# A change to a kernel

A Trainium2 kernel in raw Bass. Each change is traced through the code before it is run; then its result is given, and at the end why.

## The inputs

From the reference program:

~~~python
D_MODEL = 1024
BATCH = 1
SEQ = 256
DEPTH = 2
DEC_BATCH = 8
DEC_SEQ = 4
PAST_LEN = 1024
PAGE_SIZE = 128
N_HEADS = 8
N_KV = 2
HEAD_DIM = 64
GROUP = N_HEADS // N_KV
CMP_LEN = 32
CMP_STRIDE = 16
SEL_BLOCK = 64
N_SEL = 16
WINDOW = 512
Q_BLOCK = 128
ROPE_THETA = 10000.0
SSM_HEADS = 8
SSM_HEAD_DIM = 64
SSM_INNER = SSM_HEADS * SSM_HEAD_DIM
SSM_GROUPS = 2
SSM_STATE = 64
SSM_CONV = 4
SSM_CONV_DIM = SSM_INNER + 2 * SSM_GROUPS * SSM_STATE
SSM_CHUNK = 128
SC_DIM = 512
SC_WIDTH = 3
N_BRANCH = 3
BRANCH_DIM = 512
D_FF = 2816
N_EXPERTS = 8
TOP_K = 2
D_FF_EXPERT = 3584
N_DENSE = (DEPTH + 1) // 2
N_MOE = DEPTH // 2
EPS = 1e-6
NEG_INF = -1e30
FORCED_SCORE = 1e4
Q_DIM = N_HEADS * HEAD_DIM
KV_DIM = N_KV * HEAD_DIM
SPLITS = (Q_DIM, 6 * KV_DIM, 3 * N_HEADS, SSM_INNER, SSM_CONV_DIM, SSM_HEADS, SC_DIM, SC_DIM, SC_DIM, N_BRANCH * D_MODEL)
IN_DIM = sum(SPLITS)
kernel_name = 'nsa_ssd_shortconv_gated_hybrid_step'
~~~

The reference program's inputs, by name, type and shape:

~~~text
x_prompt: float32 [1, 256, 1024]
x_sample: float32 [8, 4, 1024]
cache_nsa_pages: float32 [2, 80, 128, 4, 2, 64]
cache_nsa_window: float32 [2, 8, 512, 2, 2, 64]
state_ssm: float32 [2, 8, 8, 64, 64]
state_ssm_conv: float32 [2, 8, 3, 768]
state_shortconv: float32 [2, 8, 2, 512]
page_table: int32 [8, 8]
norm_mix: float32 [2, 1024]
w_in: float32 [2, 1024, 7200]
q_norm: float32 [2, 64]
k_norm: float32 [2, 3, 64]
w_cmp: float32 [2, 2, 32, 64, 64]
ssm_conv_w: float32 [2, 4, 768]
ssm_conv_b: float32 [2, 768]
ssm_dt_bias: float32 [2, 8]
ssm_a_log: float32 [2, 8]
ssm_d: float32 [2, 8]
ssm_norm: float32 [2, 512]
sc_conv_w: float32 [2, 3, 512]
w_branch: float32 [2, 3, 512, 1024]
w_out: float32 [2, 1024, 1024]
norm_ffn: float32 [2, 1024]
ffn_w_gate: float32 [1, 1024, 2816]
ffn_w_up: float32 [1, 1024, 2816]
ffn_w_down: float32 [1, 2816, 1024]
moe_router: float32 [1, 1024, 8]
moe_w_gate: float32 [1, 8, 1024, 3584]
moe_w_up: float32 [1, 8, 1024, 3584]
moe_w_down: float32 [1, 8, 3584, 1024]
~~~

## The kernel

This version passes the check below. Parts that the changes do not touch are left out, as marked.

~~~python
import math
from contextlib import ExitStack
import numpy as np
import concourse.bass as bass
from concourse import mybir
D, DEPTH = 1024, 2
TP, NB, TD = 256, 8, 4
TS = NB * TD
T = TP + TS
PAST, PAGE, WIN = 1024, 128, 512
NPG = PAST // PAGE
NH, NKV, HD, GRP = 8, 2, 64, 4
STRIDE, NCS, NCP = 16, 63, 15
SEL, NMID = 64, 14
SSMI, SSMN, XBC, SC = 512, 64, 768, 512
FF, FE, NE = 2816, 3584, 8
EPS, NEG = 1e-6, -1e30
P = 128
KD = D // P
HALF = NB // 2
BPS = 16
RING = 6
MARKS = 32
SLOTF = BPS * P
NQKV, NREST = 10, 22
NCMPB = 64
MIX_BLOCKS = NQKV * KD + 2 * NCMPB + NREST * KD + 3 * KD * KD + 12 * KD + KD * KD
NFD, NFE = FF // P, FE // P
FFN_BLOCKS = NFD * 3 * KD
EXP_BLOCKS = NFE * 3 * KD
PRE_SLOTS = (2 * MIX_BLOCKS + FFN_BLOCKS) // BPS
EXP_SLOTS = EXP_BLOCKS // BPS
N_SLOTS = PRE_SLOTS + NE * EXP_SLOTS
assert (MIX_BLOCKS % BPS, FFN_BLOCKS % BPS, EXP_BLOCKS % BPS, EXP_SLOTS % RING) == (0, 0, 0, 0)
TILES = [(0, 128), (128, 128), (256, 32)]
NCHUNK = 3
def constants():
    c = {}
    eye = np.eye(P, dtype=np.float32)
    i = np.arange(P)
    c["ident"] = eye
    c["ones"] = np.ones((P, P), np.float32)
    c["head_ones"] = (i[:, None] // HD == i[None, :] // HD).astype(np.float32)
    rot = np.zeros((P, P), np.float32)
    for m in range(P):
        if m % HD < HD // 2:
            rot[m + HD // 2, m] = -1.0
        else:
            rot[m - HD // 2, m] = 1.0
    c["rot"] = rot
    row_b, row_g, row_r, row_t = i // 32, i // 16 % 2, i // 4 % 4, i % 4
    grp = row_b * 8 + row_g * 4 + row_t
    c["group_sum"] = (grp[:, None] == grp[None, :]).astype(np.float32)
    half = HD // 2
    inv = np.exp(np.float32(-math.log(10000.0)) * np.arange(half, dtype=np.float32) / np.float32(half)).astype(np.float32)
    pos = np.concatenate([np.arange(TP), PAST + np.tile(np.arange(TD), NB)]).astype(np.float32)
    ang = (pos[None, :] * inv[i % half][:, None]).astype(np.float32)
    c["cos"], c["sin"] = np.cos(ang).astype(np.float32), np.sin(ang).astype(np.float32)
    c["causal0"] = np.where(i[None, :] <= i[:, None], 0, NEG).astype(np.float32)
    c["causal1"] = np.where(np.arange(TP)[None, :] <= i[:, None] + P, 0, NEG).astype(np.float32)
    end = np.arange(NCP) * STRIDE + 31
    qp = i[:, None] + P * np.arange(2)[None, :]
    vis = end[None, None, :] <= qp[:, :, None]
    c["cmp_mask"] = np.where(vis, 0, NEG).astype(np.float32).reshape(P, -1)
    c["cmp_any"] = vis.any(-1).astype(np.float32)
    tb, tt = np.arange(TS) // TD, np.arange(TS) % TD
    new = [np.where((tb[None, :] == (row_b + HALF * h)[:, None]) & (tt[None, :] <= row_t[:, None]), 0, NEG) for h in range(2)]
    c["new_mask"] = np.concatenate(new, 1).astype(np.float32)
    c["win_mask"] = np.where(np.arange(TD)[None, :] > row_t[:, None], 0, NEG).astype(np.float32)
    c["blk_idx"] = np.broadcast_to(np.arange(1, NMID + 1, dtype=np.float32), (P, NMID))
    c["upto0"] = (i[:, None] <= i[None, :]).astype(np.float32)
    c["decay_mask0"] = ((1 - c["upto0"]) * NEG).astype(np.float32)
    same = tb[:, None] == tb[None, :]
    up = np.zeros((P, TS), np.float32)
    up[:TS] = same & (tt[:, None] <= tt[None, :])
    c["upto2"] = up
    c["decay_mask2"] = ((1 - up) * NEG).astype(np.float32)
    sb = np.zeros((P, TS), np.float32)
    sb[:TS] = same
    c["same2"] = sb
    bc = np.zeros((P, NB), np.float32)
    bc[:TS] = tb[:, None] == np.arange(NB)[None, :]
    c["in_batch"] = bc
    c["exp_rank"] = np.broadcast_to(NE - np.arange(NE, dtype=np.float32), (P, NE))
    sel = np.zeros((P, 12, P), np.float32)
    for br in range(3):
        for r in range(GRP):
            for g in range(NKV):
                sel[(g * GRP + r) * 3 + br, br * GRP + r, g * HD:(g + 1) * HD] = 1
    c["gate_sel"] = sel.reshape(P, -1)
    se = np.zeros((P, NE, P), np.float32)
    for e in range(NE):
        se[e, e] = 1
    c["exp_sel"] = se.reshape(P, -1)
    c["eps"] = np.full((P, 1), EPS, np.float32)
    return c
CONST = constants()
# ... lines 98 to 101 left out
N_CONST = _n
PAR = {"norm_mix": KD, "norm_ffn": KD, "qk_norm": 7, "conv_w": 4 * 6, "conv_b": 6, "ssm_d": 4, "ssm_norm": 4,
# ... lines 104 to 108 left out
N_PAR = _n
XBCW = 3 + TP + NB * (3 + TD)
SCW = 2 + TP + NB * (2 + TD)
def build(nc, xT_in, consts, params, wstream, page_table, kc_pages, vc_pages, slc_pages, win_kT, win_v, win_rows,
          ssm_in, conv_in, sc_in, y_out, kv_out, win_out, ssm_p_out, ssm_s_out, conv_out, sc_out):
    f32, i32 = mybir.dt.float32, mybir.dt.int32
    ALU, ACT, AX = mybir.AluOpType, mybir.ActivationFunctionType, mybir.AxisListType
    V, A = nc.vector, nc.scalar
    with ExitStack() as ctx:
        def sb(name, cols, dt=f32):
            return ctx.enter_context(nc.sbuf_tensor(name, [P, cols], dt))
        def sem(name):
            return ctx.enter_context(nc.semaphore(name))
        xT_ = sb("xT", KD * T)
        xn_ = sb("xn", KD * T)
# ... lines 124 to 127 left out
        wring = sb("wring", RING * SLOTF)
# ... lines 129 to 133 left out
        REG = 12100
        reg = sb("phase_region", REG)
        ptab = sb("ptab", NB * NPG, i32)
        def view(t, off, *dims):
            n = int(np.prod(dims))
            ap = t[:, off:off + n]
            if len(dims) == 2:
                ap = ap.rearrange("p (a b) -> p a b", b=dims[1])
            elif len(dims) == 3:
                ap = ap.rearrange("p (a b c) -> p a b c", b=dims[1], c=dims[2])
            elif len(dims) == 4:
                ap = ap.rearrange("p (a b c d) -> p a b c d", b=dims[1], c=dims[2], d=dims[3])
            return ap
        xT, xn, tmp = (view(t, 0, KD, T) for t in (xT_, xn_, tmp_))
        oN, oS, oC = (view(t, 0, 4, T) for t in (oN_, oS_, oC_))
        class Region:
            def __init__(self, at):
                self.at = at
            def __call__(self, *dims):
                ap = view(reg, self.at, *dims)
                self.at += int(np.prod(dims))
                assert self.at <= REG, self.at
                return ap
# ... lines 157 to 211 left out
        rf = Region(0)
        h = rf(NFE, T)
        cb = rf(NE, T)
        gs_ = rf(6, T)
        rl, rl2, rs1, rs2, rt = (view(reg, k * 24, 3, NE) for k in range(5))
        rm1, rm2, re, rg1, rg2 = (view(reg, 120 + k * 3, 3, 1) for k in range(5))
        combT = view(reg, 200, T)
        def C(name, rows=P):
            a, n = CONST_AT[name]
            return cst[0:rows, a:a + n]
        def PR(l, name, i=0, n=1):
            a, _ = PAR_AT[name]
            a += l * N_PAR + i
            return par[:, a:a + n]
        def bc(ap, axis, n):
            a = ap.unsqueeze(axis)
            shape = list(a.shape)
            shape[axis] = n
            return a.to_broadcast(shape)
        psum = [ctx.enter_context(nc.psum_tensor(f"bank{i}", [P, 512], f32)) for i in range(8)]
        bank_full = [sem(f"bank_full{i}") for i in range(8)]
        bank_free = [sem(f"bank_free{i}") for i in range(8)]
        w_full = [sem(f"w_full{i}") for i in range(RING)]
        w_free = [sem(f"w_free{i}") for i in range(RING)]
        pg_full = [sem(f"pg_full{i}") for i in range(3)]
        names = ("const_in x_in ptab_in table_read sq_ready std_ready xn_ready x_ready small_ready gates_ready qkv_ready "
                 "qksq_ready rq_ready qk_normed qk_ready vtok_ready kc_ready vcT_ready vc_ready smax exp_ready pt_ready otok_ready "
                 "qbd_ready scmax sc_exp pc_ready ptc_ready ssmax ss_exp pts_ready orow_ready gT_ready gB_ready attn_done "
                 "xbc_ready z_ready st_in xbcc_raw xbcc_ready scc_ready cols_ready spa sp_exp ea_ready dD_ready eb_ready seg_ready "
                 "dec_exp dec_ready tl_sub tl_ready cp_ready xdt_ready btok_ready h_ready bm_ready y_ready ysq_ready ystd_ready "
                 "oS_ready mix_done gate_sig merged_ready silu_ready h_up comb_ready combT_ready cb_ready "
                 "rl_ready re_sub re_exp kv_done hp_done hs_done cc_done win_done dve_chain act_chain pool_zero "
                 "y_done oC_ready scb_ready sc_conv hs_in").split()
        S = {n: sem(n) for n in names}
        use_of = {}
        moe_base = [0]
        MOE_USES = 2 * NFE + KD
        assert MOE_USES % 8 == 0
        def full(eng, key, it=None):
            u = use_of[key]
            n = u // 8 + 1
            eng.wait_ge(bank_full[u % 8], n if it is None else n + it * (MOE_USES // 8))
            return psum[u % 8]
        def free(key):
            return bank_free[use_of[key] % 8]
        def ready(eng, name, n):
            eng.wait_ge(S[name], n)
        FILLS = [(l, hf, what) for l in range(DEPTH) for hf in range(2) for what in ("kc", "vc", "slc0", "slc1", "win")]
        fill_dmas = {"kc": HALF * NPG, "vc": HALF * NPG, "slc0": 2 * NPG, "slc1": 2 * NPG, "win": 1 + HALF}
# ... lines 261 to 264 left out
        def page_slot(f):
            return 4096 * fill_at[f][0]
        UNITS = [(g, qt, br) for g in range(NKV) for qt in range(2) for br in range(3)]
        block = ctx.enter_context(nc.Block())
        @block.tensor
        def _(pe):
            uses = [0]
            blk = [0]
            last_slot = [-1]
            def bank(key):
                u = uses[0]
                uses[0] += 1
                use_of[key] = u
                if u >= 8:
                    pe.wait_ge(bank_free[u % 8], u // 8)
                return psum[u % 8], bank_full[u % 8]
            def wblock():
                n = blk[0]
                blk[0] += 1
                s, o = divmod(n, BPS)
                release = None
                if s != last_slot[0]:
                    pe.wait_ge(w_full[s % RING], 16 * (s // RING + 1))
                    if s > 0:
                        release = w_free[(s - 1) % RING]
                    last_slot[0] = s
                a = (s % RING) * SLOTF + o * P
                return wring[:, a:a + P], release
            def product(key, n, rhs, width=T, w=wblock):
                ps, done = bank(key)
                for k in range(n):
                    wb, release = w()
                    mm = nc.tensor.matmul(ps[:, 0:width], wb, rhs(k), start=(k == 0), stop=(k == n - 1))
                    if release is not None:
                        mm.then_inc(release, 1)
                mm.then_inc(done, 1)
            def column_sum(key, n, lhs, rhs):
                ps, done = bank(key)
                for k in range(n):
                    mm = nc.tensor.matmul(ps[:, 0:T], lhs, rhs(k), start=(k == 0), stop=(k == n - 1))
                mm.then_inc(done, 1)
            ident = C("ident")
            pe.wait_ge(S["const_in"], 32)
            for l in range(DEPTH):
# ... lines 309 to 330 left out
                nc.tensor.transpose(ps[0:24, 0:TS], gates[0:TS, 2, :], C("ident", TS)[:, 0:TS]).then_inc(done, 1)
# ... lines 332 to 518 left out
                        nc.tensor.matmul(ps[:, 0:w], C("ones", n), decay[0:n, part * 512:part * 512 + w],
                                         start=True, stop=True).then_inc(done, 1)
# ... lines 521 to 575 left out
                if l == 0:
                    for f in range(NFD):
                        product(("fg", f), KD, lambda k: xn[:, k, :])
                        product(("fu", f), KD, lambda k: xn[:, k, :])
                    pe.wait_ge(free(("fu", NFD - 1)), use_of[("fu", NFD - 1)] // 8 + 1)
                    for m in range(KD):
                        product(("fd", m), NFD, lambda k: h[:, k, :])
# ... lines 583 to 588 left out
            ready(pe, "comb_ready", 1)
            ps, done = bank(("combT",))
            for tt, (t0, n) in enumerate(TILES):
                mm = nc.tensor.transpose(ps[0:NE, t0:t0 + n], rt[0:n, tt, :], C("ident", n)[:, 0:n])
            mm.then_inc(done, 1)
            ready(pe, "combT_ready", 1)
            for e in range(NE):
                ps, done = bank(("cb", e))
                nc.tensor.matmul(ps[:, 0:T], C("exp_sel", NE)[:, e * P:(e + 1) * P], combT[0:NE, :],
                                 start=True, stop=True).then_inc(done, 1)
            base = uses[0]
            assert blk[0] == PRE_SLOTS * BPS
            with pe.Fori(0, NE) as e:
                def ebank(key, i):
                    u = base + i
                    use_of[key] = u
                    pe.wait_ge(bank_free[u % 8], e * (MOE_USES // 8) + u // 8)
                    return psum[u % 8], bank_full[u % 8]
                n = [0]
                def eproduct(key, i, nk, rhs):
                    ps, done = ebank(key, i)
                    for k in range(nk):
                        s, o = divmod(n[0], BPS)
                        n[0] += 1
                        s += PRE_SLOTS
                        if o == 0:
                            pe.wait_ge(w_full[s % RING], e * (16 * EXP_SLOTS // RING) + 16 * (s // RING + 1))
                        a = (s % RING) * SLOTF + o * P
                        mm = nc.tensor.matmul(ps[:, 0:T], wring[:, a:a + P], rhs(k), start=(k == 0), stop=(k == nk - 1))
                        if o == 0:
                            mm.then_inc(w_free[(s - 1) % RING], 1)
                    mm.then_inc(done, 1)
                for f in range(NFE):
                    eproduct(("eg", f), 2 * f, KD, lambda k: xn[:, k, :])
                    eproduct(("eu", f), 2 * f + 1, KD, lambda k: xn[:, k, :])
                u = use_of[("eu", NFE - 1)]
                pe.wait_ge(bank_free[u % 8], e * (MOE_USES // 8) + u // 8 + 1)
                for m in range(KD):
                    eproduct(("ed", m), 2 * NFE + m, NFE, lambda k: h[:, k, :])
        @block.sync
        def _(sp):
            sp.dma_start(cst[:, :], consts).then_inc(S["const_in"], 16)
            sp.dma_start(par[:, :], params).then_inc(S["const_in"], 16)
            sp.dma_start(xT_[:, :], xT_in).then_inc(S["x_in"], 16)
            def load(pos, index):
                sp.dma_start(wring[:, pos * SLOTF:(pos + 1) * SLOTF],
                             wstream[index, :, :].rearrange("a p n -> (a p) n")).then_inc(w_full[pos], 16)
            for s in range(RING):
                load(s, bass.ds(s, 1))
            rounds = (N_SLOTS - RING) // RING
            with sp.Fori(0, rounds) as i:
                for s in range(RING):
                    sp.wait_ge(w_free[s], i + 1)
                    load(s, bass.ds(i * RING + (RING + s), 1))
            for s in range(RING * (rounds + 1), N_SLOTS):
                sp.wait_ge(w_free[s % RING], s // RING)
                load(s % RING, bass.ds(s, 1))
            ready(sp, "x_ready", 4)
            sp.dma_start(y_out, xT_[:, :]).then_inc(S["y_done"], 16)
            sp.wait_ge(S["y_done"], 16)
        @block.gpsimd
        def _(pool):
            pool.dma_start(ptab[0:1, :], page_table).then_inc(S["ptab_in"], 16)
            ready(pool, "ptab_in", 16)
            n_pool = kc_pages.shape[0] // DEPTH
            def fill(f):
# ... lines 655 to 663 left out
                if what == "win":
                    pool.dma_start(view(pages, at, HALF, WIN),
                                   win_kT[l, :, hf * HALF:(hf + 1) * HALF, :]).then_inc(pg_full[pos], 16)
                    for bi in range(HALF):
                        pool.dma_start(view(pages, at + 2048 + bi * 512, 4, P),
                                       win_v[l, hf * HALF + bi]).then_inc(pg_full[pos], 16)
                    return
                src, width, b0, nb = {"kc": (kc_pages, P, 0, HALF), "vc": (vc_pages, P, 0, HALF),
# ... lines 672 to 713 left out
        def _(act):
            chain, marks = [0], [0]
            def link(ins):
                chain[0] += 1
                ins.then_inc(S["act_chain"], 1)
                act.wait_ge(S["act_chain"], chain[0])
            def copy(out, in_):
                return A.activation(out, in_, ACT.Copy)
            def evac(key, out, cols, rows=P, name=None):
                ps = full(act, key)
                src = ps[0:rows, 0:cols]
                if len(out.shape) == 3:
                    src = src.rearrange("p (a b) -> p a b", b=out.shape[2])
                copy(out, src).then_inc(free(key), 1)
            def signal(name):
                marks[0] += 1
                k = marks[0] % MARKS
                A.activation(mark[0:1, k:k + 1], eps[0:1, :], ACT.Copy).then_inc(S[name], 1)
# ... lines 732 to 735 left out
            def rms(l, which):
                A.activation(tmp_[:, :], xT_[:, :], ACT.Square).then_inc(S["sq_ready"], 1)
                ps = full(act, ("ss", l, which))
                A.activation(std[:, :], ps[:, 0:T], ACT.Sqrt, bias=eps, scale=1.0 / D).then_inc(free(("ss", l, which)), 1)
            for l in range(DEPTH):
# ... lines 741 to 842 left out
                ready(act, "y_ready", l + 1)
                A.activation(tmp[:, 0:4, :], oS, ACT.Square).then_inc(S["ysq_ready"], 1)
                ps = full(act, ("yss", l))
                A.activation(std[:, :], ps[:, 0:T], ACT.Sqrt, bias=eps, scale=1.0 / SSMI).then_inc(free(("yss", l)), 1)
# ... lines 847 to 849 left out
                for m in range(KD):
                    for k3 in range(3):
                        ps = full(act, ("gate", l, m, k3))
                        if m >= 2 and k3 == 0:
                            ready(act, "gate_sig", l * KD + m - 1)
                        A.activation(gs_[:, (m % 2) * 3 + k3, :], ps[:, 0:T], ACT.Sigmoid).then_inc(free(("gate", l, m, k3)), 1)
                ready(act, "x_ready", 2 * l + 1)
                rms(l, 1)
                if l == 0:
                    for f in range(NFD):
                        ps = full(act, ("fg", f))
                        if f >= 2:
                            act.wait_ge(free(("fu", f - 2)), use_of[("fu", f - 2)] // 8 + 1)
                        A.activation(gs_[:, f % 2, :], ps[:, 0:T], ACT.Silu).then_inc(free(("fg", f)), 1)
            ready(act, "re_sub", 1)
            A.activation(re, re, ACT.Exp).then_inc(S["re_exp"], 1)
            evac(("combT",), combT[0:NE, :], T, NE)
            signal("combT_ready")
            for e in range(NE):
                evac(("cb", e), cb[:, e, :], T)
            signal("cb_ready")
            with act.Fori(0, NE) as e:
                for f in range(NFE):
                    ps = full(act, ("eg", f), e)
                    u = use_of[("eu", f - 2 if f >= 2 else NFE - 2 + f)]
                    back = 0 if f >= 2 else MOE_USES // 8
                    act.wait_ge(bank_free[u % 8], e * (MOE_USES // 8) + (u // 8 + 1 - back))
                    A.activation(gs_[:, f % 2, :], ps[:, 0:T], ACT.Silu).then_inc(free(("eg", f)), 1)
        @block.vector
        def _(dve):
            chain, marks = [0], [0]
            def link(ins):
                chain[0] += 1
                ins.then_inc(S["dve_chain"], 1)
                dve.wait_ge(S["dve_chain"], chain[0])
            def signal(name):
                marks[0] += 1
                k = MARKS + marks[0] % MARKS
                V.memset(mark[0:1, k:k + 1], 0.0).then_inc(S[name], 1)
            def after(key):
                dve.wait_ge(free(key), use_of[key] // 8 + 1)
            dve.wait_ge(S["const_in"], 32)
            dve.wait_ge(S["x_in"], 16)
            V.memset(std[:, :], 0.0)
            V.memset(reg[:, :], 0.0).then_inc(S["pool_zero"], 1)
            def rms(l, which, w):
                dve.wait_ge(free(("ss", l, which)), use_of[("ss", l, which)] // 8 + 1)
                link(V.reciprocal(std[:, :], std[:, :]))
                for k in range(KD):
                    last = V.scalar_tensor_tensor(xn[:, k, :], xT[:, k, :], PR(l, w, k), std[:, :], ALU.mult, ALU.mult)
                last.then_inc(S["xn_ready"], 1)
                dve.wait_ge(S["xn_ready"], 2 * l + which + 1)
            for l in range(DEPTH):
# ... lines 903 to 931 left out
                    V.tensor_reduce(mx[:, n % 2, :], s, AX.X, ALU.max, negate=True).then_inc(S["smax"], 1)
# ... lines 933 to 966 left out
                    V.tensor_reduce(smx[:, 0:1], S_c[:, 0:NCS], AX.X, ALU.max, negate=True).then_inc(S["scmax"], 1)
                    ready(dve, "sc_exp", it + 1)
                    link(V.reciprocal(srs[:, 0:1], ssm[:, 0:1]))
                    V.tensor_scalar(S_c[:, 0:NCS], S_c[:, 0:NCS], srs[:, 0:1], None, ALU.mult).then_inc(S["pc_ready"], 1)
# ... lines 971 to 996 left out
                        V.tensor_reduce(smx[:, br:br + 1], S_s[:, 0:ncol + TS], AX.X, ALU.max, negate=True).then_inc(S["ssmax"], 1)
# ... lines 998 to 1027 left out
                V.tensor_copy(sp_v, tmp_[:, 0:24].rearrange("p (a b) -> p a b", a=3)).then_inc(S["attn_done"], 1)
                dve.wait_ge(S["attn_done"], l + 1)
                link(V.tensor_scalar(sp_e, sp_v, -1.0, None, ALU.mult))
                V.tensor_tensor(sp_e, sp_e, sp_v, ALU.max).then_inc(S["spa"], 1)
# ... lines 1032 to 1085 left out
                V.tensor_tensor(oC, oC, scc, ALU.mult).then_inc(S["oC_ready"], 1)
# ... lines 1087 to 1096 left out
                    V.tensor_tensor(d3, bc(up, 1, NH), bc(dta[0:n, c, :], 2, n), ALU.mult).then_inc(S["dD_ready"], 1)
# ... lines 1098 to 1100 left out
                    V.tensor_tensor(tail[0:n, :], acs[0:n, NH:], acs[0:n, 0:NH], ALU.subtract).then_inc(S["tl_sub"], 1)
# ... lines 1102 to 1107 left out
                    V.tensor_tensor(d3, d3, bc(mk, 1, NH), ALU.add).then_inc(S["seg_ready"], 1)
# ... lines 1109 to 1171 left out
                V.tensor_tensor(oS, oS, zs, ALU.mult).then_inc(S["y_ready"], 1)
# ... lines 1173 to 1194 left out
                for m in range(KD):
                    ps = full(dve, ("o", l, m))
                    V.tensor_tensor(xT[:, m, :], xT[:, m, :], ps[:, 0:T], ALU.add).then_inc(free(("o", l, m)), 1)
                signal("x_ready")
                rms(l, 1, "norm_ffn")
                if l == 0:
                    for f in range(NFD):
                        g_u = use_of[("fg", f)]
                        dve.wait_ge(bank_free[g_u % 8], g_u // 8 + 1)
                        ps = full(dve, ("fu", f))
                        V.tensor_tensor(h[:, f, :], gs_[:, f % 2, :], ps[:, 0:T], ALU.mult).then_inc(free(("fu", f)), 1)
                    for m in range(KD):
                        ps = full(dve, ("fd", m))
                        V.tensor_tensor(xT[:, m, :], xT[:, m, :], ps[:, 0:T], ALU.add).then_inc(free(("fd", m)), 1)
                    signal("x_ready")
                    after(("fd", 7))
            link(V.memset(rl, 0.0))
            ps = full(dve, ("router",))
            V.tensor_copy(rl[0:TS, 2, :], ps[0:TS, 16:24])
            V.tensor_copy(rl[:, 0:2, :], ps[:, 0:16].rearrange("p (a b) -> p a b", a=2)).then_inc(free(("router",)), 1)
            after(("router",))
            rank = bc(C("exp_rank"), 1, 3)
            def best(src, sel, m):
                link(V.tensor_reduce(m, src, AX.X, ALU.max))
                link(V.tensor_tensor(sel, src, m.to_broadcast([P, 3, NE]), ALU.is_equal))
                link(V.tensor_tensor(sel, sel, rank, ALU.mult))
                link(V.tensor_reduce(rg1, sel, AX.X, ALU.max))
                link(V.tensor_tensor(sel, rank, rg1.to_broadcast([P, 3, NE]), ALU.is_equal))
# ... lines 1223 to 1225 left out
            V.tensor_tensor(re, rm2, rm1, ALU.subtract).then_inc(S["re_sub"], 1)
# ... lines 1227 to 1232 left out
            V.tensor_tensor(rt, rt, rs2, ALU.add).then_inc(S["comb_ready"], 1)
            ready(dve, "cb_ready", 1)
            with dve.Fori(0, NE) as e:
                for f in range(NFE):
                    g_u = use_of[("eg", f)]
                    dve.wait_ge(bank_free[g_u % 8], e * (MOE_USES // 8) + g_u // 8 + 1)
                    ps = full(dve, ("eu", f), e)
                    V.tensor_tensor(h[:, f, :], gs_[:, f % 2, :], ps[:, 0:T], ALU.mult).then_inc(free(("eu", f)), 1)
                for m in range(KD):
                    ps = full(dve, ("ed", m), e)
                    V.tensor_tensor(gs_[:, 2 + m % 2, :], ps[:, 0:T], cb[:, bass.ds(e, 1), :].rearrange("p a t -> p (a t)"), ALU.mult)\
                        .then_inc(free(("ed", m)), 1)
                    u = use_of[("ed", m)]
                    dve.wait_ge(bank_free[u % 8], e * (MOE_USES // 8) + u // 8 + 1)
                    last = V.tensor_tensor(xT[:, m, :], xT[:, m, :], gs_[:, 2 + m % 2, :], ALU.add)
            signal("x_ready")
def blocks(w):
    K, N = w.shape
    return w.reshape(K // P, P, N // P, P).transpose(2, 0, 1, 3)
def head_tiles(cols):
    return cols.reshape(NKV, GRP, HD).transpose(1, 0, 2).reshape(-1)
def weight_stream(a):
    out = np.empty((N_SLOTS * BPS, P, P), np.float32)
    at = 0
    def put(b):
        nonlocal at
        b = b.reshape(-1, P, P)
        out[at:at + len(b)] = b
        at += len(b)
# ... lines 1262 to 1293 left out
def feature_cols(v, n):
    return v.reshape(-1, P).T.reshape(P, -1)
def layer_params(a):
    out = np.zeros((P, DEPTH, N_PAR), np.float32)
    def put(l, name, v):
        at, n = PAR_AT[name]
        out[:, l, at:at + n] = v.reshape(P, n)
    for l in range(DEPTH):
        put(l, "norm_mix", feature_cols(a["norm_mix"][l], KD))
        put(l, "norm_ffn", feature_cols(a["norm_ffn"][l], KD))
        qk = np.concatenate([np.tile(a["q_norm"][l], (4, 2)), np.tile(a["k_norm"][l], (1, 2))])
# ... lines 1305 to 1310 left out
        put(l, "dt_bias", np.tile(a["ssm_dt_bias"][l], (P, 1)))
        put(l, "a_log", np.tile(a["ssm_a_log"][l], (P, 1)))
# ... lines 1313 to 1318 left out
def kernel(**inputs):
# ... lines 1320 to 1324 left out
    def ext(name, arr):
        arr = np.ascontiguousarray(arr)
        arrays["in_" + name] = arr
        args.append(nc.dram_tensor("in_" + name, arr.shape, mybir.dt.from_np(arr.dtype), kind="ExternalInput").ap())
    def out(name, shape):
        args.append(nc.dram_tensor("out_" + name, shape, mybir.dt.float32, kind="ExternalOutput").ap())
# ... lines 1331 to 1362 left out
    rows = kv[:, :, 0:2].reshape(DEPTH, T, 4, NKV, HD)
# ... lines 1364 to 1377 left out
    return tuple(np.ascontiguousarray(v) for v in (
        y[:TP].reshape(1, TP, D), y[TP:].reshape(NB, TD, D), nsa_p, nsa_s, win_p, win_s, ssm_p, ssm_s,
        conv_p, conv_s, sc_p, sc_s))
~~~

## The check

Each version is built for the chip and then run in the instruction-level simulator with its race detector on. The run must end, and the outputs must be finite and agree with the reference within bounds. A version can fail by a data race, a semaphore race, a deadlock, NaN or inf, wrong values, a read of memory that it has not written, or a refusal by the build. The simulator fills memory that was never written with NaN and refuses most reads of bytes that still belong to an earlier tile.

## Change 1, to the kernel above

~~~diff
--- before.py
+++ after.py
@@ -21,6 +21,8 @@
 BPS = 16
 RING = 6
 MARKS = 32
+CAP = 96
+MAX_PASSES = NE + 2 * (TP + NB * TD) // (CAP + 1)
 SLOTF = BPS * P
 NQKV, NREST = 10, 22
 NCMPB = 64
@@ -81,6 +83,8 @@
     bc = np.zeros((P, NB), np.float32)
     bc[:TS] = tb[:, None] == np.arange(NB)[None, :]
     c["in_batch"] = bc
+    c["iota"] = np.broadcast_to(np.arange(T, dtype=np.float32), (P, T))
+    c["before"] = (i[:, None] < i[None, :]).astype(np.float32)
     c["exp_rank"] = np.broadcast_to(NE - np.arange(NE, dtype=np.float32), (P, NE))
     sel = np.zeros((P, 12, P), np.float32)
     for br in range(3):
@@ -88,10 +92,6 @@
             for g in range(NKV):
                 sel[(g * GRP + r) * 3 + br, br * GRP + r, g * HD:(g + 1) * HD] = 1
     c["gate_sel"] = sel.reshape(P, -1)
-    se = np.zeros((P, NE, P), np.float32)
-    for e in range(NE):
-        se[e, e] = 1
-    c["exp_sel"] = se.reshape(P, -1)
     c["eps"] = np.full((P, 1), EPS, np.float32)
     return c
 CONST = constants()
@@ -134,6 +134,7 @@
         REG = 12100
         reg = sb("phase_region", REG)
         ptab = sb("ptab", NB * NPG, i32)
+        passes = sb("passes", 3 * 16, i32)
         def view(t, off, *dims):
             n = int(np.prod(dims))
             ap = t[:, off:off + n]
@@ -210,12 +211,21 @@
         hs = rd(NB, GRP, HD)
         bm = rd(NB, P)
         rf = Region(0)
-        h = rf(NFE, T)
-        cb = rf(NE, T)
+        h = rf(NFD, T)
         gs_ = rf(6, T)
-        rl, rl2, rs1, rs2, rt = (view(reg, k * 24, 3, NE) for k in range(5))
-        rm1, rm2, re, rg1, rg2 = (view(reg, 120 + k * 3, 3, 1) for k in range(5))
-        combT = view(reg, 200, T)
+        rm = Region(0)
+        xtok = rm(3, D)
+        he = rm(NFE, CAP)
+        xe = rm(KD, CAP)
+        pick, pickw = rm(3, CAP), rm(3, CAP)
+        spread = rm(T)
+        yT, yS = rm(KD, CAP), rm(KD, P)
+        sg = rm(2, 2 * CAP)
+        rl, rl2, rs1, rs2, rt, rank, mask = (rm(3, NE) for k in range(7))
+        rm1, rm2, re, rg1, rg2 = (rm(3, 1) for k in range(5))
+        cnt, runs, en1, en2, en3 = (rm(NE) for k in range(5))
+        le, lei = rm(16, NE), rm(16, NE)
+        tabf = rm(3 * 16)
         def C(name, rows=P):
             a, n = CONST_AT[name]
             return cst[0:rows, a:a + n]
@@ -234,28 +244,33 @@
         w_full = [sem(f"w_full{i}") for i in range(RING)]
         w_free = [sem(f"w_free{i}") for i in range(RING)]
         pg_full = [sem(f"pg_full{i}") for i in range(3)]
-        names = ("const_in x_in ptab_in table_read sq_ready std_ready xn_ready x_ready small_ready gates_ready qkv_ready "
-                 "qksq_ready rq_ready qk_normed qk_ready vtok_ready kc_ready vcT_ready vc_ready smax exp_ready pt_ready otok_ready "
-                 "qbd_ready scmax sc_exp pc_ready ptc_ready ssmax ss_exp pts_ready orow_ready gT_ready gB_ready attn_done "
-                 "xbc_ready z_ready st_in xbcc_raw xbcc_ready scc_ready cols_ready spa sp_exp ea_ready dD_ready eb_ready seg_ready "
-                 "dec_exp dec_ready tl_sub tl_ready cp_ready xdt_ready btok_ready h_ready bm_ready y_ready ysq_ready ystd_ready "
-                 "oS_ready mix_done gate_sig merged_ready silu_ready h_up comb_ready combT_ready cb_ready "
-                 "rl_ready re_sub re_exp kv_done hp_done hs_done cc_done win_done dve_chain act_chain pool_zero "
-                 "y_done oC_ready scb_ready sc_conv hs_in").split()
+        names = ("const_in x_in ptab_in sq_ready xn_ready x_ready small_ready gates_ready qkv_ready qksq_ready "
+                 "rq_ready qk_normed qk_ready vtok_ready vcT_ready vc_ready smax exp_ready pt_ready otok_ready "
+                 "qbd_ready scmax sc_exp pc_ready ptc_ready ssmax ss_exp pts_ready orow_ready gT_ready attn_done "
+                 "xbc_ready st_in xbcc_raw xbcc_ready scc_ready cols_ready spa sp_exp ea_ready dD_ready eb_ready "
+                 "seg_ready dec_exp dec_ready tl_sub tl_ready cp_ready xdt_ready btok_ready h_ready bm_ready "
+                 "y_ready ysq_ready oS_ready mix_done gate_sig merged_ready silu_ready cnt_ready pick_ready "
+                 "table_ready zero_ready re_sub re_exp kv_done hp_done hs_done cc_done win_done dve_chain "
+                 "act_chain pool_zero y_done oC_ready scb_ready sc_conv hs_in").split()
         S = {n: sem(n) for n in names}
         use_of = {}
         moe_base = [0]
-        MOE_USES = 2 * NFE + KD
+        MOE_USES = 32
         assert MOE_USES % 8 == 0
         def full(eng, key, it=None):
             u = use_of[key]
             n = u // 8 + 1
             eng.wait_ge(bank_full[u % 8], n if it is None else n + it * (MOE_USES // 8))
             return psum[u % 8]
+        def freed(eng, key, it=None, back=0):
+            u = use_of[key]
+            n = u // 8 + 1 - back * (MOE_USES // 8)
+            eng.wait_ge(bank_free[u % 8], n if it is None else it * (MOE_USES // 8) + n)
         def free(key):
             return bank_free[use_of[key] % 8]
         def ready(eng, name, n):
             eng.wait_ge(S[name], n)
+        DOWN = ((0, 3), (3, 3), (6, 2))
         FILLS = [(l, hf, what) for l in range(DEPTH) for hf in range(2) for what in ("kc", "vc", "slc0", "slc1", "win")]
         fill_dmas = {"kc": HALF * NPG, "vc": HALF * NPG, "slc0": 2 * NPG, "slc1": 2 * NPG, "win": 1 + HALF}
         fill_at, fill_sum = {}, [0, 0, 0]
@@ -586,45 +601,113 @@
                     mm = nc.tensor.matmul(ps[0:n, NE * tt:NE * tt + NE], xn[:, k, t0:t0 + n],
                                           PR(1, "router", NE * k, NE), start=(k == 0), stop=(k == KD - 1))
             mm.then_inc(done, 1)
-            ready(pe, "comb_ready", 1)
-            ps, done = bank(("combT",))
             for tt, (t0, n) in enumerate(TILES):
-                mm = nc.tensor.transpose(ps[0:NE, t0:t0 + n], rt[0:n, tt, :], C("ident", n)[:, 0:n])
+                for hf in range(2):
+                    ps, done = bank(("xtk", tt, hf))
+                    for k in range(4):
+                        mm = nc.tensor.transpose(ps[0:n, k * P:(k + 1) * P], xn[:, 4 * hf + k, t0:t0 + n], ident)
+                    mm.then_inc(done, 1)
+            ready(pe, "cnt_ready", 1)
+            ps, done = bank(("cnt",))
+            for tt, (t0, n) in enumerate(TILES):
+                nc.tensor.matmul(ps[:, 0:NE], C("ones", n), mask[0:n, tt, :], start=(tt == 0), stop=(tt == 2))
+            for tt, (t0, n) in enumerate(TILES):
+                o = ps[0:n, NE * (tt + 1):NE * (tt + 2)]
+                for t2 in range(tt):
+                    nc.tensor.matmul(o, C("ones")[:, 0:n], mask[:, t2, :], start=(t2 == 0), stop=False)
+                mm = nc.tensor.matmul(o, C("before", n)[:, 0:n], mask[0:n, tt, :], start=(tt == 0), stop=True)
             mm.then_inc(done, 1)
-            ready(pe, "combT_ready", 1)
-            for e in range(NE):
-                ps, done = bank(("cb", e))
-                nc.tensor.matmul(ps[:, 0:T], C("exp_sel", NE)[:, e * P:(e + 1) * P], combT[0:NE, :],
-                                 start=True, stop=True).then_inc(done, 1)
+            at = [0]
+            inloop = [None]
+            def pbank(key):
+                u = base + at[0]
+                at[0] += 1
+                use_of[key] = u
+                pe.wait_ge(bank_free[u % 8], inloop[0] * (MOE_USES // 8) + u // 8)
+                return psum[u % 8], bank_full[u % 8]
+            def gather(bank_, key):
+                for hf in range(2):
+                    ps, done = bank_((key, hf))
+                    for k in range(4):
+                        for tt, (t0, n) in enumerate(TILES):
+                            c0 = (4 * hf + k) * P
+                            mm = nc.tensor.matmul(ps[:, k * CAP:(k + 1) * CAP], xtok[0:n, tt, c0:c0 + P], pick[0:n, tt, :],
+                                                  start=(tt == 0), stop=(tt == 2))
+                    mm.then_inc(done, 1)
+            def to_slots(key):
+                for hf in range(2):
+                    ps, done = pbank((key, hf))
+                    for k in range(4):
+                        mm = nc.tensor.transpose(ps[0:CAP, k * P:(k + 1) * P], yT[:, 4 * hf + k, :], ident)
+                    mm.then_inc(done, 1)
+            def scatter(key):
+                for m in range(KD):
+                    ps, done = pbank((key, m))
+                    nc.tensor.matmul(ps[:, 0:T], yS[0:CAP, m, :], spread[0:CAP, :], start=True, stop=True).then_inc(done, 1)
+            ready(pe, "pick_ready", 1)
+            gather(bank, "xe0")
+            ready(pe, "table_ready", 1)
+            n_pass = pe.value_load(passes[0:1, 32:33], min_val=NE, max_val=MAX_PASSES)
+            freed(pe, ("xe0", 1))
             base = uses[0]
             assert blk[0] == PRE_SLOTS * BPS
-            with pe.Fori(0, NE) as e:
-                def ebank(key, i):
-                    u = base + i
-                    use_of[key] = u
-                    pe.wait_ge(bank_free[u % 8], e * (MOE_USES // 8) + u // 8)
-                    return psum[u % 8], bank_full[u % 8]
-                n = [0]
-                def eproduct(key, i, nk, rhs):
-                    ps, done = ebank(key, i)
-                    for k in range(nk):
-                        s, o = divmod(n[0], BPS)
-                        n[0] += 1
-                        s += PRE_SLOTS
-                        if o == 0:
-                            pe.wait_ge(w_full[s % RING], e * (16 * EXP_SLOTS // RING) + 16 * (s // RING + 1))
-                        a = (s % RING) * SLOTF + o * P
-                        mm = nc.tensor.matmul(ps[:, 0:T], wring[:, a:a + P], rhs(k), start=(k == 0), stop=(k == nk - 1))
-                        if o == 0:
-                            mm.then_inc(w_free[(s - 1) % RING], 1)
+            with pe.Fori(0, n_pass) as i:
+                inloop[0] = i
+                nb = [0]
+                def wmul(out, rhs, start, stop):
+                    s, o = divmod(nb[0], BPS)
+                    nb[0] += 1
+                    s += PRE_SLOTS
+                    if o == 0:
+                        pe.wait_ge(w_full[s % RING], i * (16 * EXP_SLOTS // RING) + 16 * (s // RING + 1))
+                    a = (s % RING) * SLOTF + o * P
+                    mm = nc.tensor.matmul(out, wring[:, a:a + P], rhs, start=start, stop=stop)
+                    if o == 0:
+                        mm.then_inc(w_free[(s - 1) % RING], 1)
+                    return mm
+                def gate_up(q):
+                    ps, done = pbank(("gu", q))
+                    for f in range(2):
+                        for part in range(2):
+                            c0 = (2 * part + f) * CAP
+                            for k in range(KD):
+                                mm = wmul(ps[:, c0:c0 + CAP], xe[:, k, :], k == 0, k == KD - 1)
                     mm.then_inc(done, 1)
-                for f in range(NFE):
-                    eproduct(("eg", f), 2 * f, KD, lambda k: xn[:, k, :])
-                    eproduct(("eu", f), 2 * f + 1, KD, lambda k: xn[:, k, :])
-                u = use_of[("eu", NFE - 1)]
-                pe.wait_ge(bank_free[u % 8], e * (MOE_USES // 8) + u // 8 + 1)
-                for m in range(KD):
-                    eproduct(("ed", m), 2 * NFE + m, NFE, lambda k: h[:, k, :])
+                use_of[("dn", 2)] = base + MOE_USES - 1
+                use_of[("xe", 1)] = base + MOE_USES - 4
+                use_of[("sp", 2)] = base + 16
+                freed(pe, ("xe", 1), i, 1)
+                gate_up(0)
+                gate_up(1)
+                freed(pe, ("dn", 2), i, 1)
+                to_slots("yt")
+                gate_up(2)
+                gate_up(3)
+                freed(pe, ("yt", 1), i)
+                freed(pe, ("sp", 2), i, 1)
+                scatter("sc")
+                for tt, (t0, n) in enumerate(TILES):
+                    ps, done = pbank(("sp", tt))
+                    nc.tensor.transpose(ps[0:CAP, 0:n], pickw[0:n, tt, :], C("ident", n)[:, 0:n]).then_inc(done, 1)
+                for q in range(4, NFE // 2):
+                    gate_up(q)
+                pe.wait_ge(S["pick_ready"], i + 2)
+                gather(pbank, "xe")
+                freed(pe, ("gu", NFE // 2 - 1), i)
+                for d, (m0, nm) in enumerate(DOWN):
+                    ps, done = pbank(("dn", d))
+                    for m in range(nm):
+                        for k in range(NFE):
+                            mm = wmul(ps[:, m * CAP:(m + 1) * CAP], he[:, k, :], k == 0, k == NFE - 1)
+                    mm.then_inc(done, 1)
+                assert at[0] == MOE_USES and nb[0] == EXP_BLOCKS
+                assert (use_of[("dn", 2)], use_of[("xe", 1)], use_of[("sp", 2)]) == (base + 31, base + 28, base + 16)
+            inloop[0] = n_pass - 1
+            freed(pe, ("dn", 2), n_pass - 1)
+            to_slots("yt_last")
+            freed(pe, ("yt_last", 1), n_pass - 1)
+            freed(pe, ("sp", 2), n_pass - 1)
+            scatter("sc_last")
         @block.sync
         def _(sp):
             sp.dma_start(cst[:, :], consts).then_inc(S["const_in"], 16)
@@ -635,14 +718,29 @@
                              wstream[index, :, :].rearrange("a p n -> (a p) n")).then_inc(w_full[pos], 16)
             for s in range(RING):
                 load(s, bass.ds(s, 1))
-            rounds = (N_SLOTS - RING) // RING
+            known = PRE_SLOTS + RING
+            rounds = (known - RING) // RING
             with sp.Fori(0, rounds) as i:
                 for s in range(RING):
                     sp.wait_ge(w_free[s], i + 1)
                     load(s, bass.ds(i * RING + (RING + s), 1))
-            for s in range(RING * (rounds + 1), N_SLOTS):
+            for s in range(RING * (rounds + 1), known):
                 sp.wait_ge(w_free[s % RING], s // RING)
                 load(s % RING, bass.ds(s, 1))
+            ready(sp, "table_ready", 1)
+            n_pass = sp.value_load(passes[0:1, 32:33], min_val=NE, max_val=MAX_PASSES)
+            def pass_slots(i, ex, first, last):
+                for s in range(first, last):
+                    pos = (PRE_SLOTS + s) % RING
+                    sp.wait_ge(w_free[pos], i * (EXP_SLOTS // RING) + (PRE_SLOTS + s) // RING)
+                    load(pos, bass.ds(ex * EXP_SLOTS + (PRE_SLOTS + s), 1))
+            with sp.Fori(0, n_pass - 1) as i:
+                ex = sp.value_load(passes[0:1, bass.ds(i, 1)], min_val=0, max_val=NE - 1)
+                pass_slots(i, ex, RING, EXP_SLOTS)
+                ex2 = sp.value_load(passes[0:1, bass.ds(i + 1, 1)], min_val=0, max_val=NE - 1)
+                pass_slots(i + 1, ex2, 0, RING)
+            ex = sp.value_load(passes[0:1, bass.ds(n_pass - 1, 1)], min_val=0, max_val=NE - 1)
+            pass_slots(n_pass - 1, ex, RING, EXP_SLOTS)
             ready(sp, "x_ready", 4)
             sp.dma_start(y_out, xT_[:, :]).then_inc(S["y_done"], 16)
             sp.wait_ge(S["y_done"], 16)
@@ -863,18 +961,43 @@
                         A.activation(gs_[:, f % 2, :], ps[:, 0:T], ACT.Silu).then_inc(free(("fg", f)), 1)
             ready(act, "re_sub", 1)
             A.activation(re, re, ACT.Exp).then_inc(S["re_exp"], 1)
-            evac(("combT",), combT[0:NE, :], T, NE)
-            signal("combT_ready")
-            for e in range(NE):
-                evac(("cb", e), cb[:, e, :], T)
-            signal("cb_ready")
-            with act.Fori(0, NE) as e:
-                for f in range(NFE):
-                    ps = full(act, ("eg", f), e)
-                    u = use_of[("eu", f - 2 if f >= 2 else NFE - 2 + f)]
-                    back = 0 if f >= 2 else MOE_USES // 8
-                    act.wait_ge(bank_free[u % 8], e * (MOE_USES // 8) + (u // 8 + 1 - back))
-                    A.activation(gs_[:, f % 2, :], ps[:, 0:T], ACT.Silu).then_inc(free(("eg", f)), 1)
+            for tt, (t0, n) in enumerate(TILES):
+                for hf in range(2):
+                    evac(("xtk", tt, hf), xtok[0:n, tt, 512 * hf:512 * hf + 512], 512, n)
+            def take(key, out, rows, cols, it):
+                ps = full(act, key, it)
+                src = ps[0:rows, 0:cols]
+                if len(out.shape) == 3:
+                    src = src.rearrange("p (a b) -> p a b", b=out.shape[2])
+                copy(out, src).then_inc(free(key), 1)
+            def take_slots(key, it):
+                for hf in range(2):
+                    take((key, hf), yS[0:CAP, 4 * hf:4 * hf + 4, :], CAP, 512, it)
+            def take_gather(key, it):
+                for hf in range(2):
+                    take((key, hf), xe[:, 4 * hf:4 * hf + 4, :], P, 4 * CAP, it)
+            ready(act, "zero_ready", 1)
+            take_gather("xe0", None)
+            ready(act, "table_ready", 1)
+            n_pass = act.value_load(passes[0:1, 32:33], min_val=NE, max_val=MAX_PASSES)
+            with act.Fori(0, n_pass) as i:
+                def silu(q):
+                    ps = full(act, ("gu", q), i)
+                    freed(act, ("gu", q - 2 if q >= 2 else NFE // 2 - 2 + q), i, 0 if q >= 2 else 1)
+                    A.activation(sg[:, q % 2, :], ps[:, 0:2 * CAP], ACT.Silu).then_inc(S["silu_ready"], 1)
+                silu(0)
+                silu(1)
+                take_slots("yt", i)
+                silu(2)
+                silu(3)
+                for tt, (t0, n) in enumerate(TILES):
+                    take(("sp", tt), spread[0:CAP, t0:t0 + n], CAP, n, i)
+                for q in range(4, NFE // 2):
+                    silu(q)
+                take_gather("xe", i)
+                for d, (m0, nm) in enumerate(DOWN):
+                    take(("dn", d), yT[:, m0:m0 + nm, :], P, nm * CAP, i)
+            take_slots("yt_last", n_pass - 1)
         @block.vector
         def _(dve):
             chain, marks = [0], [0]
@@ -1213,16 +1336,17 @@
             V.tensor_copy(rl[0:TS, 2, :], ps[0:TS, 16:24])
             V.tensor_copy(rl[:, 0:2, :], ps[:, 0:16].rearrange("p (a b) -> p a b", a=2)).then_inc(free(("router",)), 1)
             after(("router",))
-            rank = bc(C("exp_rank"), 1, 3)
+            prefer = bc(C("exp_rank"), 1, 3)
             def best(src, sel, m):
                 link(V.tensor_reduce(m, src, AX.X, ALU.max))
                 link(V.tensor_tensor(sel, src, m.to_broadcast([P, 3, NE]), ALU.is_equal))
-                link(V.tensor_tensor(sel, sel, rank, ALU.mult))
+                link(V.tensor_tensor(sel, sel, prefer, ALU.mult))
                 link(V.tensor_reduce(rg1, sel, AX.X, ALU.max))
-                link(V.tensor_tensor(sel, rank, rg1.to_broadcast([P, 3, NE]), ALU.is_equal))
+                link(V.tensor_tensor(sel, prefer, rg1.to_broadcast([P, 3, NE]), ALU.is_equal))
             best(rl, rs1, rm1)
             link(V.scalar_tensor_tensor(rl2, rs1, NEG, rl, ALU.mult, ALU.add))
             best(rl2, rs2, rm2)
+            V.tensor_tensor(mask, rs1, rs2, ALU.add).then_inc(S["cnt_ready"], 1)
             V.tensor_tensor(re, rm2, rm1, ALU.subtract).then_inc(S["re_sub"], 1)
             ready(dve, "re_exp", 1)
             link(V.tensor_scalar(rg1, re, 1.0, None, ALU.add))
@@ -1230,21 +1354,66 @@
             link(V.tensor_tensor(rg2, re, rg1, ALU.mult))
             link(V.tensor_tensor(rt, rs1, rg1.to_broadcast([P, 3, NE]), ALU.mult))
             link(V.tensor_tensor(rs2, rs2, rg2.to_broadcast([P, 3, NE]), ALU.mult))
-            V.tensor_tensor(rt, rt, rs2, ALU.add).then_inc(S["comb_ready"], 1)
-            ready(dve, "cb_ready", 1)
-            with dve.Fori(0, NE) as e:
-                for f in range(NFE):
-                    g_u = use_of[("eg", f)]
-                    dve.wait_ge(bank_free[g_u % 8], e * (MOE_USES // 8) + g_u // 8 + 1)
-                    ps = full(dve, ("eu", f), e)
-                    V.tensor_tensor(h[:, f, :], gs_[:, f % 2, :], ps[:, 0:T], ALU.mult).then_inc(free(("eu", f)), 1)
+            link(V.tensor_tensor(rt, rt, rs2, ALU.add))
+            ps = full(dve, ("cnt",))
+            link(V.tensor_copy(cnt, ps[:, 0:NE]))
+            V.tensor_copy(rank[0:TS, 2, :], ps[0:TS, 3 * NE:4 * NE])
+            V.tensor_copy(rank[:, 0:2, :], ps[:, NE:3 * NE].rearrange("p (a b) -> p a b", a=2)).then_inc(free(("cnt",)), 1)
+            freed(dve, ("cnt",))
+            link(V.scalar_tensor_tensor(rank, rank, 1000.0, mask, ALU.add, ALU.mult))
+            link(V.tensor_scalar(rank, rank, -1000.0, None, ALU.add))
+            link(V.tensor_scalar(runs, cnt, float(CAP), 1.0, ALU.is_gt, ALU.add))
+            link(V.tensor_scalar(en1, cnt, 2.0 * CAP, None, ALU.is_gt))
+            link(V.tensor_tensor(runs, runs, en1, ALU.add))
+            src = runs
+            for step, dst in ((1, en1), (2, en2), (4, en3)):
+                V.tensor_copy(dst[:, 0:step], src[:, 0:step])
+                link(V.tensor_tensor(dst[:, step:NE], src[:, step:NE], src[:, 0:NE - step], ALU.add))
+                src = dst
+            link(V.tensor_tensor(le, bc(en3, 1, 16), bc(C("iota")[:, 0:16], 2, NE), ALU.is_le))
+            link(V.tensor_reduce(tabf[:, 0:16], le, AX.X, ALU.add))
+            link(V.tensor_scalar(tabf[:, 0:16], tabf[:, 0:16], NE - 1.0, None, ALU.min))
+            link(V.tensor_tensor(lei, le, bc(runs, 1, 16), ALU.mult))
+            link(V.tensor_reduce(tabf[:, 16:32], lei, AX.X, ALU.add))
+            link(V.tensor_tensor(tabf[:, 16:32], C("iota")[:, 0:16], tabf[:, 16:32], ALU.subtract))
+            link(V.tensor_scalar(tabf[:, 16:32], tabf[:, 16:32], float(CAP), 2.0 * CAP, ALU.mult, ALU.min))
+            V.tensor_copy(tabf[:, 32:33], en3[:, NE - 1:NE])
+            link(V.memset(tabf[:, 33:48], 0.0))
+            V.tensor_copy(passes[0:1, :], tabf[0:1, :]).then_inc(S["table_ready"], 1)
+            ready(dve, "table_ready", 1)
+            def make_pick(i):
+                ex = dve.value_load(passes[0:1, bass.ds(i, 1)], min_val=0, max_val=NE - 1)
+                slot = dve.value_load(passes[0:1, bass.ds(i + 16, 1)], min_val=0, max_val=2 * CAP)
+                for tt, (t0, n) in enumerate(TILES):
+                    mine = rank[0:n, tt, bass.ds(ex, 1)]
+                    slots = C("iota", n)[:, bass.ds(slot, CAP)]
+                    V.tensor_scalar(pickw[0:n, tt, :], slots, mine, rt[0:n, tt, bass.ds(ex, 1)], ALU.is_equal, ALU.mult)
+                    last = V.tensor_scalar(pick[0:n, tt, :], slots, mine, None, ALU.is_equal)
+                last.then_inc(S["pick_ready"], 1)
+            V.memset(yT, 0.0)
+            V.memset(spread, 0.0).then_inc(S["zero_ready"], 1)
+            make_pick(0)
+            n_pass = dve.value_load(passes[0:1, 32:33], min_val=NE, max_val=MAX_PASSES)
+            def add_scatter(key, it):
                 for m in range(KD):
-                    ps = full(dve, ("ed", m), e)
-                    V.tensor_tensor(gs_[:, 2 + m % 2, :], ps[:, 0:T], cb[:, bass.ds(e, 1), :].rearrange("p a t -> p (a t)"), ALU.mult)\
-                        .then_inc(free(("ed", m)), 1)
-                    u = use_of[("ed", m)]
-                    dve.wait_ge(bank_free[u % 8], e * (MOE_USES // 8) + u // 8 + 1)
-                    last = V.tensor_tensor(xT[:, m, :], xT[:, m, :], gs_[:, 2 + m % 2, :], ALU.add)
+                    ps = full(dve, (key, m), it)
+                    last = V.tensor_tensor(xT[:, m, :], xT[:, m, :], ps[:, 0:T], ALU.add)
+                    last.then_inc(free((key, m)), 1)
+            with dve.Fori(0, n_pass) as i:
+                def up(q):
+                    dve.wait_ge(S["silu_ready"], i * (NFE // 2) + q + 1)
+                    ps = full(dve, ("gu", q), i)
+                    V.tensor_tensor(he[:, 2 * q:2 * q + 2, :], sg[:, q % 2, :].rearrange("p (a b) -> p a b", a=2),
+                                    ps[:, 2 * CAP:4 * CAP].rearrange("p (a b) -> p a b", a=2), ALU.mult)\
+                        .then_inc(free(("gu", q)), 1)
+                for q in range(4):
+                    up(q)
+                add_scatter("sc", i)
+                full(dve, ("sp", 2), i)
+                make_pick(i + 1)
+                for q in range(4, NFE // 2):
+                    up(q)
+            add_scatter("sc_last", n_pass - 1)
             signal("x_ready")
 def blocks(w):
     K, N = w.shape
~~~

### Trace

1. Hunks in order.
- Constants: CAP = 96 and MAX_PASSES = 8 + 576//97 = 13. Adds `iota` (288 columns) and `before` (128), drops `exp_sel` (1024).
- SBUF: adds `passes` (48 int32). `rf` shrinks, and `gs_` moves to 6336..8064. The new region `rm` holds xtok, he, xe, pick, pickw, spread, yT, yS, sg, the router tiles, le, lei and tabf.
- Semaphores: some names dropped, four added (cnt_ready, pick_ready, table_ready, zero_ready). MOE_USES = 32, `freed` and `DOWN` are added.
- PE: token transposes `xtk`, counts `cnt`, first gather `xe0`, then a loop over n_pass.
- SP: weight loads indexed by an expert read from the table.
- ACT: evacuates `xtk` and `xe0`, then runs a new loop.
- DVE: mask, ranks, pass table, `make_pick`, new loop.

2. Space. The `rm` columns: xtok 3072, he 2688 (5760), xe 768 (6528), pick and pickw 576 (7104), spread 288 (7392), yT 768 (8160), yS 1024 (9184), sg 384 (9568), seven router tiles 168 (9736), five scalars 15 (9751), five rows 40 (9791), le and lei 256 (10047), tabf 48 (10095). This is under REG = 12100. The constants shrink by 608 columns and `passes` adds 48, so space closes.

3. Does the table stay in bounds? Runs per expert are 1 + (cnt > 96) + (cnt > 192). Two experts at 193 and one at 97 use 483 of the 576 picks and give five extra passes, so 13 at most. `make_pick(i + 1)` reads entry 13 at most, out of 16. At i = n_pass the expert is clipped to 7 and the slot is 0. The slot is at most 192, and 192 + 96 = 288, the width of `iota`. In bounds.

4. Bank numbering in the loop. gu0,1 take base+0,1; yt 2,3; gu2,3 4,5; sc 6..13; sp 14..16; gu4..13 17..26; xe 27,28; dn 29..31. That is 32 uses, and the preset values (dn2 = 31, xe1 = 28, sp2 = 16) agree. At i = 0, `freed(pe, ("dn", 2), i, 1)` reduces to use base-1, which is ("xe0", 1). On pass i the threshold is 4i + u//8, as `pbank` has it. The numbering closes.

5. Loop buffers.
- sg: `silu(q)` waits for gu q-2 to be freed by DVE; for q < 2 it waits for gu 12+q of the pass before.
- he: `up(0)` of pass i+1 follows the silu of a matmul issued after the dn matmuls. The Trainium skill states that matmuls complete in program order.
- yT: the dn evacuation comes after the yt transposes of the same pass.
- yS: `scatter` waits for ("yt", 1).
- pick and pickw: `make_pick(i + 1)` waits `full(dve, ("sp", 2), i)`, which follows the earlier gather and the pickw transposes on PE.
- spread: the sp banks fill after the sc matmuls that read it.
No open pair inside the loop.

6. Can the weight stream stall? EXP_BLOCKS = 672 gives 42 slots, 7 rounds of 6. SP preloads six slots past PRE_SLOTS. Within a pass it loads slots 6..41, then 0..5 of the next pass. Slot 41 is released by the first block of the next pass, whose slot 0 needs only slot 36 released earlier. No cycle.

7. PSUM groups. A gu bank takes four groups one after another. Each start clears bits over the bank but leaves data, and every earlier group is already complete. The `cnt` and gather banks work the same way. ACT reads the gate half and DVE waits on silu_ready before reading the up half, so the two reads do not overlap.

8. Who orders xtok before its first read? The writer is ACT: `evac(("xtk", tt, hf), xtok[0:n, tt, 512 * hf:512 * hf + 512], 512, n)`, six copies, each incrementing its own bank_free. The first reader is PE, in `gather(bank, "xe0")`, through `xtok[0:n, tt, c0:c0 + P]`. Between the xtk transposes and that read, PE waits on cnt_ready, on the `cnt` bank, on pick_ready and on the xe0 banks.

9. What do those bank waits cover? Backward from base: xe0_1 is base-1, xe0_0 base-2, cnt base-3, xtk(2,1) base-4, xtk(2,0) base-5, xtk(1,1) base-6, xtk(1,0) base-7, xtk(0,1) base-8, xtk(0,0) base-9, router base-10. `bank` waits for the release of use u-8. So cnt waits on base-11, xe0_0 on base-10 (the router, freed by DVE), and xe0_1 on base-9 (xtk(0,0)). The first gather therefore starts with no xtk evacuation waited for, and the second covers only xtk(0,0). xtk(0,1) to xtk(2,1) are not covered.

10. Does pick_ready carry the order indirectly? DVE's last wait on ACT before `make_pick(0)` is `ready(dve, "re_exp", 1)`. ACT raises re_exp on its Exp, ahead of all six copies in its queue. After that DVE waits only on the `cnt` bank (PE), its own chain, the release it makes itself, and table_ready (its own). zero_ready runs from DVE to ACT, the wrong direction. No path goes from an xtk copy to pick_ready.

11. Do the later waits help? `freed(pe, ("xe0", 1))` does imply that ACT finished the xtk copies, because ACT evacuates xe0 after them. It stands after `gather(bank, "xe0")`, so it protects gathers inside the loop only. `full(act, ...)` orders PE's transposes before ACT's copies and does not order the copies before PE's later read. The engines are separate instruction streams that synchronise only by semaphores, as the Trainium skill's architecture page says. The write and read of xtok are unordered.

12. Remaining places. yT and spread are zeroed before zero_ready, which ACT awaits before xe0, so their first PE reads are ordered. The pass table is written by DVE and every engine's value_load waits on table_ready. Rank rows that no copy writes are not read by `make_pick`, which takes `0:n`. Whether the moved `gs_` meets other mixer tiles depends on lines left out.

13. Forecast. DVE's long chain may let the copies finish first in time, so values could come out right. The missing order holds on every schedule, though, and the race detector should report ACT's write of xtok against PE's read in the first gather. No printed line points to an earlier failure.

Verdict before the run: it fails with a data race (chance of passing: 7 in 100).

### Result

The version failed with a data race.

~~~text
RaceCondition: Single-core race (core 0)
READ(phase_region) without proper synchronization with prior op WRITE(phase_region) which is Activation instruction #470, but this READ is only synchronized with Activation instructions through #469.
Prior Instruction I-7569 : ACT Activation wait:S[bank_full5]>=65 out=[dt.float32@phase_region_set:[[12100, 128], [1, 512]]] in=[dt.float32@bank5_set:[[512, 128], [1, 512]], 0, 1, 0] func=ActivationFunctionType.Copy  update:S[bank_free5]++1
Current Instruction I-4351 :  PE Matmult wait:S[bank_free4]>=65 out=[dt.float32@bank4_set:[[512, 128], [1, 96]]] in=[dt.float32@phase_region_set+6528:[[12100, 128], [1, 96]], dt.float32@phase_region_set:[[12100, 128], [1, 128]]] start_tensor_calc=True stop_tensor_calc=False tile_size=(128, 128) tile_position=(0, 0) 
~~~

## Trying a fix

Steps 8 to 10 found it: Activation #470 (I-7569, bank_full5>=65) is the xtk(0,0) copy into xtok, and I-4351 is xe0's first gather, whose bank_free4>=65 counts only the router release. PE needs a wait on the last xtk release, which covers all six in-order copies.

~~~diff
--- before.py
+++ after.py
@@ -646,4 +646,5 @@
                     nc.tensor.matmul(ps[:, 0:T], yS[0:CAP, m, :], spread[0:CAP, :], start=True, stop=True).then_inc(done, 1)
             ready(pe, "pick_ready", 1)
+            freed(pe, ("xtk", 2, 1))
             gather(bank, "xe0")
             ready(pe, "table_ready", 1)
~~~

The release of xtk(2,1) is ACT's sixth copy, so its count orders the whole xtok write before the gather. Nothing ACT does up to that copy needs the gather, so no cycle arises; bank numbers and space stay unchanged. The loop's buffers, counts and weight order check out on the printed lines. What remains is a fault hidden behind the first gather, likely only through region sharing with left-out mixer tiles. Chance of passing: 86 in 100.

The patched version passed the check.

The run confirms that the added wait orders the `xtok` copies before the first gather, and no second fault showed; the patched version was not run on a chip. The patch cures the fault. It orders slightly more than the data needs: `xe0_0` reads only columns 0..511, so it could start after xtk(2,0), with the wait on xtk(2,1) before the second half. That overlap is given up.

## Why change 1 failed

The deciding rule is in the Trainium skill's architecture page: engines run in parallel and synchronise only by semaphores, and unsynchronised access to the same memory is a real hazard. Before the change ACT's staged `combT` had its own signal, `signal("combT_ready")`, which PE awaited; `xtok` got none. On a chip PE could read stale `xtok`, giving wrong expert inputs. DVE's long chain may hide it (not run).

The trace in hindsight. The forecast before the first run was right, and for the true cause. Steps 9 and 10 decided it, and both hold on recounting: no bank wait and no relayed signal ahead of the first gather covers all six copies. Step 12 left the moved `gs_` open on left-out lines; the pass shows no race there in the simulator.

To carry over. When a change adds an SBUF staging buffer filled by one engine and read by another, check that a wait ahead of the read covers the last copy it reads, directly or through a chain of semaphores; here the wait inside `bank` covers only the use eight back and what the releasing engine had done or waited for before it, and a signal relayed through a third engine covers only what that engine had itself done or waited for.
